# A change to a kernel

A Trainium2 kernel in Tile for eight cores. Each change is traced through the code before it is run; then its result is given, and at the end why.

## The inputs

From the reference program:

~~~python
D_MODEL = 1024
BATCH = 1
SEQ = 256
DEPTH = 2
CHUNK = 64
HEAD_DIM = 64
MIX_WIDTH = D_MODEL
A_WIDTH = 3 * MIX_WIDTH // 8
B_WIDTH = 3 * MIX_WIDTH // 8
LRU_WIDTH = MIX_WIDTH - A_WIDTH - B_WIDTH
A_HEADS = A_WIDTH // HEAD_DIM
A_KV_HEADS = 2
A_GROUP = A_HEADS // A_KV_HEADS
B_HEADS = B_WIDTH // HEAD_DIM
WINDOW = 128
WINDOW_CHUNKS = WINDOW // CHUNK
B_LEFT_CHUNKS = 8
B_BAND = (B_LEFT_CHUNKS + 1) * CHUNK
REL_CLIP = 256
LRU_BLOCKS = 4
LRU_BLOCK_W = LRU_WIDTH // LRU_BLOCKS
CONV_WIDTH = 4
LRU_C = 8.0
ROT_DIM = HEAD_DIM // 4
ROPE_THETA = 500000.0
N_MEM = 256
CROSS_HEADS = 4
CROSS_HEAD_DIM = D_MODEL // CROSS_HEADS
D_FF = ((8 * D_MODEL // 3 + 127) // 128) * 128
EPS = 1e-6
NEG_INF = -1e30
MIX_SIZES = [A_WIDTH, A_KV_HEADS * HEAD_DIM, A_KV_HEADS * HEAD_DIM,
             B_WIDTH, B_WIDTH, B_WIDTH,
             LRU_WIDTH, LRU_WIDTH]
MIX_IN = sum(MIX_SIZES)
MIX_SPLITS = [int(v) for v in np.cumsum(MIX_SIZES)[:-1]]
~~~

The reference program's inputs, by name, type and shape, before any split over the cores:

~~~text
x: bfloat16 [1, 256, 1024]
mem: bfloat16 [1, 256, 1024]
ffn1_norm: bfloat16 [2, 1024]
ffn1_w_in: bfloat16 [2, 1024, 5632]
ffn1_w_out: bfloat16 [2, 2816, 1024]
mix_norm: bfloat16 [2, 1024]
w_in: bfloat16 [2, 1024, 2304]
attn_sinks: bfloat16 [2, 6]
rel_bias: bfloat16 [2, 6, 513]
conv_w: bfloat16 [2, 4, 256]
conv_b: bfloat16 [2, 256]
rg_a_w: bfloat16 [2, 4, 64, 64]
rg_a_b: bfloat16 [2, 256]
rg_x_w: bfloat16 [2, 4, 64, 64]
rg_x_b: bfloat16 [2, 256]
lru_lambda: bfloat16 [2, 256]
group_norm: bfloat16 [2, 1024]
w_out: bfloat16 [2, 1024, 1024]
cross_norm: bfloat16 [2, 1024]
mem_norm: bfloat16 [2, 1024]
w_cq: bfloat16 [2, 1024, 1024]
w_ckv: bfloat16 [2, 1024, 2048]
w_co: bfloat16 [2, 1024, 1024]
ffn2_norm: bfloat16 [2, 1024]
ffn2_w_in: bfloat16 [2, 1024, 5632]
ffn2_w_out: bfloat16 [2, 2816, 1024]
final_norm: bfloat16 [1024]
~~~

## The kernel

This version passes the check below.

~~~python
import numpy as np
import ml_dtypes
from concourse import mybir
import concourse.bass as bass
from concourse.dve_ops import TENSOR_MUL_SAT
A = mybir.AluOpType
F = mybir.ActivationFunctionType
X = mybir.AxisListType.X
BF = mybir.dt.bfloat16
F32 = mybir.dt.float32
FR = mybir.dt.float32r
G8 = [list(range(8))]
EPS = 1e-6
NEG = -1e30
OFF = 4.0
DLY = 5.0
BGC = 1.5
LIM = 43.0
CORES = ("core_a", "core_b", "hbm")
PAIRS = ("core_a", "core_b")
def input_shard_spec():
    return {
        "ffn1_w_out": (None, CORES, None),
        "ffn2_w_out": (None, CORES, None),
        "w_out": (None, None, CORES),
        "w_cq": (None, None, PAIRS),
        "w_co": (None, PAIRS, None),
        "conv_w": (None, None, PAIRS),
        "conv_b": (None, PAIRS),
        "rg_a_w": (None, PAIRS, None, None),
        "rg_x_w": (None, PAIRS, None, None),
        "rg_a_b": (None, PAIRS),
        "rg_x_b": (None, PAIRS),
        "lru_lambda": (None, PAIRS),
    }
def _consts():
    bf = ml_dtypes.bfloat16
    ident = np.eye(128, dtype=np.float32)
    anti = ident[::-1].copy()
    ones = np.ones((128, 128), np.float32)
    blk = np.zeros((128, 128), np.float32)
    blk[:64, :64] = 1
    blk[64:, 64:] = 1
    rot = np.zeros((128, 128), np.float32)
    for d in range(8):
        rot[d + 8, d] = -1.0
        rot[d, d + 8] = 1.0
    half = 0.5 * ident
    ind = np.zeros((128, 128), np.float32)
    ind[0, :64] = 1
    ind[1, 64:] = 1
    cb = np.stack([ident, anti, ones, blk, rot, half, ind], axis=1).astype(bf)
    pos = np.arange(256, dtype=np.float64)
    inv = 500000.0 ** (-np.arange(0, 16, 2, dtype=np.float64) / 16)
    ang = pos[None, :] * inv[:, None]
    cs = np.concatenate([np.cos(ang), np.cos(ang)], 0)
    sn = np.concatenate([np.sin(ang), np.sin(ang)], 0)
    tab = np.stack([cs, sn], axis=1).astype(np.float32)
    m0 = np.zeros((2, 128), np.float32)
    m0[0, 64:] = NEG
    m1 = np.zeros((2, 256), np.float32)
    m1[0, 0:64] = NEG
    m1[0, 192:256] = NEG
    m1[1, 0:128] = NEG
    m = np.zeros((2, 2, 386), np.float32)
    m[:, :, 0:128] = m0[:, None, :]
    m[:, :, 129:385] = m1[:, None, :]
    return cb, tab, m.astype(bf)
def kernel(tc, ins, outs):
    nc = tc.nc
    V, S, PE, SY, GP = nc.vector, nc.scalar, nc.tensor, nc.sync, nc.gpsimd
    act = S.activation
    cb_np, tab_np, m0_np = _consts()
    cb_d = nc.inline_tensor(cb_np, name="c_mats")
    tab_d = nc.inline_tensor(tab_np, name="c_rope")
    m0_d = nc.inline_tensor(m0_np, name="c_m0")
    S.preload_act_table_set("natural_log_exp_and_others")
    pid = nc.sync.partition_id()
    pidt = nc.tensor.partition_id()
    headg = nc.gpsimd.partition_id() % 6
    tq = pidt % 2
    head = pid % 6
    kvg = head // 3
    blk = pid // 2
    from contextlib import ExitStack
    with ExitStack() as es:
        wp = es.enter_context(tc.sbuf_pool(name="wp", bufs=1))
        sp = es.enter_context(tc.sbuf_pool(name="sp", bufs=2))
        pp = es.enter_context(tc.psum_pool(name="pp", bufs=1))
        def W(shape, dt, name, tag=None, bufs=1):
            return wp.tile(shape, dt, name=name, tag=tag or name, bufs=bufs)
        def ps(shape, dt=F32):
            return pp.tile(shape, dt, name="ps", tag="ps", bufs=6)
        def psb(shape, dt=F32):
            return pp.tile(shape, dt, name="pb", tag="pb", bufs=2)
        def sb(shape, dt, tag, bufs=None):
            if bufs:
                return sp.tile(shape, dt, name=tag, tag=tag, bufs=bufs)
            return sp.tile(shape, dt, name=tag, tag=tag, bufs=2 if tag[:-1] in ("xT", "xs", "xb", "fx") else 1)
        cb = W([128, 7, 128], BF, "cb")
        SY.dma_start(out=cb[:], in_=cb_d[:, :, :])
        ident, anti, ones, blkones, rot, halfI, ind = (cb[:, i, :] for i in range(7))
        cr = W([128, 4, 128], FR, "cr")
        identF = W([128, 128], F32, "identF")
        identR, halfR, rotR, onesR = (cr[:, i, :] for i in range(4))
        xtm = W([128, 2, 1024], BF, "xtm", "tm")
        SY.dma_start(out=xtm[:], in_=ins["x"][0].rearrange("(t p) d -> p t d", p=128))
        xsm = W([128, 2, 128], BF, "xsm")
        SY.dma_start(out=xsm[:], in_=ins["x"][0][:, bass.ds(pid * 128, 128)].rearrange("(t p) d -> p t d", p=128))
        grow1 = W([16, 128], BF, "grow1")
        SY.dma_start(out=grow1[:], in_=ins["ffn1_norm"].rearrange("l (k p) -> (l k) p", p=128))
        epsb = W([128, 1], F32, "epsb")
        V.memset(epsb[:], EPS)
        V.tensor_copy(identR, ident)
        V.tensor_copy(identF[:], ident)
        V.tensor_copy(halfR, halfI)
        V.tensor_copy(rotR, rot)
        V.tensor_copy(onesR, ones)
        ln16 = W([128, 1], F32, "ln16")
        V.memset(ln16[:], float(np.log(1.0 / 16.0)))
        Wf, Wo, Wm, Wy, Wyc, Wq, Wkv, Wco = {}, {}, {}, {}, {}, {}, {}, {}
        def load_ffn(l, f):
            w = W([128, 8, 704], BF, f"wf{l}{f}", "wf", 2)
            src = ins[f"ffn{f}_w_in"][l]
            for c in range(2):
                kk = slice(c * 4, c * 4 + 4)
                for u in range(2):
                    SY.dma_start(
                        out=w[:, kk, u * 352:(u + 1) * 352],
                        in_=src[c * 512:(c + 1) * 512, bass.ds(pid * 352 + u * 2816, 352)].rearrange("(k p) f -> p k f", p=128))
                    if u and c == 0:
                        yield
            yield
            Wf[l, f] = w
            o = W([128, 3, 1024], BF, f"wo{l}{f}", "wo", 2)
            osrc = ins[f"ffn{f}_w_out"][l]
            SY.dma_start(out=o[:, 0:2, :], in_=osrc[0:256, :].rearrange("(k p) f -> p k f", p=128))
            SY.dma_start(out=o[0:96, 2, :], in_=osrc[256:352, :])
            Wo[l, f] = o
            yield
        def load_mix(l):
            w = W([128, 8, 512], BF, f"wm{l}", "wm", 1)
            src = ins["w_in"][l].rearrange("(k p) f -> p k f", p=128)
            offs = [head * 64, head * 64 + 640, kvg * 64 + 384, head * 64 + 1024, kvg * 64 + 512, head * 64 + 1408,
                    blk * 64 + 1792, blk * 64 + 2048]
            for i, o in enumerate(offs):
                SY.dma_start(out=w[:, :, i * 64:(i + 1) * 64], in_=src[:, :, bass.ds(o, 64)])
                if i % 2:
                    yield
            Wm[l] = w
            y = W([128, 6, 128], BF, f"wy{l}")
            wsrc = ins["w_out"][l]
            SY.dma_start(out=y[0:64, :, :], in_=wsrc[0:384, :].rearrange("(s d) f -> d s f", d=64))
            SY.dma_start(out=y[64:128, :, :], in_=wsrc[384:768, :].rearrange("(s d) f -> d s f", d=64))
            yc = W([64, 4, 128], BF, f"wyc{l}")
            SY.dma_start(out=yc[:], in_=wsrc[768:1024, :].rearrange("(s d) f -> d s f", d=64))
            Wy[l], Wyc[l] = y, yc
            yield
        def load_cross(l):
            q = W([128, 8, 256], BF, f"wq{l}", "wq", 1)
            SY.dma_start(out=q[:], in_=ins["w_cq"][l].rearrange("(k p) f -> p k f", p=128))
            yield
            kv = W([128, 8, 512], BF, f"wkv{l}", "wkv", 1)
            src = ins["w_ckv"][l].rearrange("(k p) f -> p k f", p=128)
            for u in range(2):
                SY.dma_start(out=kv[:, :, u * 256:(u + 1) * 256], in_=src[:, :, bass.ds(blk * 256 + u * 1024, 256)])
                yield
            co = W([128, 2, 1024], BF, f"wco{l}", "wco", 1)
            SY.dma_start(out=co[:], in_=ins["w_co"][l].rearrange("(k p) f -> p k f", p=128))
            Wq[l], Wkv[l], Wco[l] = q, kv, co
            yield
        grow = W([100, 128], BF, "grow")
        V.memset(grow[:], 0.0)
        for i, nm in ((1, "mix_norm"), (3, "mem_norm"), (2, "cross_norm"), (4, "ffn2_norm")):
            GP.dma_start(out=grow[i * 16:(i + 1) * 16, :], in_=ins[nm].rearrange("l (k p) -> (l k) p", p=128))
        lrow = W([16, 64], BF, "lrow")
        for l in range(2):
            GP.dma_start(out=lrow[l * 4:l * 4 + 4, :], in_=ins["conv_w"][l])
        for j, nm in enumerate(["conv_b", "rg_a_b", "rg_x_b", "lru_lambda"]):
            GP.dma_start(out=lrow[8 + 2 * j:10 + 2 * j, :], in_=ins[nm][:, :])
        wax2 = W([64, 2, 2, 64], BF, "wax2")
        GP.dma_start(out=wax2[:, :, 0, :], in_=ins["rg_a_w"][:, 0, :, :].rearrange("l c d -> c l d"))
        GP.dma_start(out=wax2[:, :, 1, :], in_=ins["rg_x_w"][:, 0, :, :].rearrange("l c d -> c l d"))
        wax = [wax2[:, l] for l in range(2)]
        tab = W([16, 2, 256], F32, "tab")
        GP.dma_start(out=tab[:], in_=tab_d[:, :, :])
        amt = W([2, 2, 386], BF, "amt")
        GP.dma_start(out=amt[:], in_=m0_d[:, :, :])
        sk = ins["attn_sinks"][:, :]
        for c in (128, 385):
            GP.dma_start(out=amt[:, :, c:c + 1], in_=bass.AP(sk.tensor, headg * 1, [[0, 2], [6, 2], [1, 1]]))
        am = [(amt[:, l, 0:129], amt[:, l, 129:386]) for l in range(2)]
        TB = []
        rb = ins["rel_bias"][:, :, :]
        for l in range(2):
            tb = W([128, 2, 128], BF, f"tb{l}")
            GP.dma_start(out=tb[:], in_=bass.AP(rb.tensor, headg * 513 + (l * 6 * 513 + 129), [[1, 128], [128, 2], [1, 128]]))
            TB.append(tb)
        gnr = ins["group_norm"]
        for o in range(2):
            for l in range(2):
                GP.dma_start(out=grow[80 + l * 10:86 + l * 10, o * 64:(o + 1) * 64], in_=gnr[l][o * 384:(o + 1) * 384].rearrange("(s d) -> s d", d=64))
        for l in range(2):
            GP.dma_start(out=grow[86 + l * 10:90 + l * 10, 0:64], in_=gnr[l][768:1024].rearrange("(s d) -> s d", d=64))
        late = {}
        def load_mem():
            late["m"] = mtm = W([128, 2, 1024], BF, "mtm", "tm")
            SY.dma_start(out=mtm[:], in_=ins["mem"][0].rearrange("(t p) d -> p t d", p=128))
            yield
        def load_fin():
            late["g"] = gfin = W([128, 1024], BF, "gfin", "wq", 1)
            SY.dma_start(out=gfin[:], in_=ins["final_norm"][:].partition_broadcast(128))
            yield
        LQ = [("f01", load_ffn(0, 1)), ("m0", load_mix(0)), ("mem", load_mem()), ("c0", load_cross(0)), ("f02", load_ffn(0, 2)),
              ("f11", load_ffn(1, 1)), ("m1", load_mix(1)), ("c1", load_cross(1)), ("f12", load_ffn(1, 2)), ("fin", load_fin())]
        loaded = {}
        now = [0.0]
        def ld(n=1, until=None):
            while LQ and (n > 0 if until is None else until not in loaded):
                try:
                    next(LQ[0][1])
                    n -= 1
                except StopIteration:
                    loaded[LQ.pop(0)[0]] = now[0]
        scr = W([1, 1], BF, "scr")
        scrf = W([1, 1], F32, "scrf")
        def token(tile):
            if not LQ:
                return
            a = tile[(slice(0, 1),) * 2] if len(tile.shape) == 2 else tile[0:1, 0, 0:1]
            if tile.dtype == BF:
                SY.dma_start(out=scr[:], in_=a)
            else:
                SY.dma_start(out=scrf[:], in_=a.bitcast(F32) if tile.dtype == FR else a)
            ld(1)
        ld(until="f01")
        ld(until="m0")
        gcol1 = W([128, 16], F32, "gcol1")
        p = psb([128, 16], BF)
        PE.transpose(p[:], grow1[:], ident[0:16, 0:16])
        V.tensor_copy(gcol1[:], p[:])
        gcol = W([128, 100], F32, "gcol")
        def gcol_setup():
            p = psb([128, 100], BF)
            PE.transpose(p[:], grow[:], ident[0:100, 0:100])
            V.tensor_copy(gcol[:], p[:])
            yield
        xT0 = []
        for t in range(2):
            xt = sb([128, 8, 128], BF, f"xT{t}")
            for hf in range(2):
                p = ps([128, 4, 128], BF)
                for k in range(4):
                    PE.transpose(p[:, k, :], xtm[:, t, (hf * 4 + k) * 128:(hf * 4 + k + 1) * 128], ident)
                (V.tensor_copy if hf else S.copy)(xt[:, hf * 4:hf * 4 + 4, :], p[:])
            xT0.append(xt)
        xs = []
        for t in range(2):
            p = ps([128, 128], BF)
            PE.transpose(p[:], xsm[:, t, :], ident)
            x0 = sb([128, 128], F32, f"xs{t}")
            V.tensor_copy(x0[:], p[:])
            xs.append(x0)
        def scale_rows(w, n, gc, col, width):
            for k in range(n):
                if k % 3 == 2:
                    act(w[:, k, 0:width], w[:, k, 0:width], F.Copy, scale=gc[:, col + k:col + k + 1])
                else:
                    V.tensor_scalar(w[:, k, 0:width], w[:, k, 0:width], gc[:, col + k:col + k + 1], None, A.mult)
                if k % 2:
                    yield
        def gather(t, src, tag, pat="R p f -> S p R f", parts=128, width=128, dt=BF, tok_src=None):
            dst = sb([parts, 8, width], dt, f"{tag}{t}")
            with tc.collective(replica_groups=G8, shared_outs=[dst[:]], sems=1, stream=f"h{t}") as cc:
                inc = cc.remote_dma_broadcast_einops(dst[:], src[:], remote_sem=cc.sems[0], repeat=pat)
                cc.wait_inc(cc.sems[0], inc, acquire=[dst[:]])
            if tag != "gc":
                token(tok_src or src)
            return dst
        def a2a(t, src, tag, width, dt=BF):
            dst = sb([128, 8, width], dt, f"{tag}{t}")
            with tc.collective(replica_groups=G8, shared_outs=[dst[:]], sems=1, stream=f"h{t}") as cc:
                inc = cc.remote_dma_broadcast_einops(dst[:], src[:], remote_sem=cc.sems[0], rearrange="R p S f -> S p R f")
                cc.wait_inc(cc.sems[0], inc, acquire=[dst[:]])
            token(src)
            return dst
        def squares(t, xT, n=8, parts=128, tag="sq"):
            sq = sb([parts, n, 128], BF, f"{tag}{t}")
            h = n // 2
            if xT.dtype == FR:
                xT = xT[:].bitcast(F32)
            act(sq[:, 0:h, :], xT[:, 0:h, :], F.Square)
            V.tensor_tensor(sq[:, h:n, :], xT[:, h:n, :], xT[:, h:n, :], A.mult)
            return sq
        def rstd(dst, src, d, parts, tag, bias=None):
            ln = dst if dst.dtype == F32 else sb([128, 128], F32, tag)[0:parts, 0:src.shape[-1]]
            act(ln, src, F.Ln, scale=1.0 / d, bias=epsb[0:parts, :])
            if bias is None:
                act(dst, ln, F.Exp, scale=-0.5)
            else:
                act(dst, ln, F.Exp, scale=-0.5, bias=bias)
        def rows(t, sq):
            p = ps([128, 128])
            for k in range(8):
                PE.matmul(p[:], ones, sq[:, k, :], start=k == 0, stop=k == 7)
            r = sb([128, 128], F32, f"rb{t}")
            rstd(r[:], p[:], 1024.0, 128, f"lnr{t}")
            return r
        def update(t, pacc, hl=False, g=True):
            xb = sb([128, 2, 128] if hl else [128, 128], BF, f"xh{t}" if hl else f"xb{t}")
            hi = xb[:, 0, :] if hl else xb[:]
            V.tensor_tensor(hi, pacc, xs[t][:], A.add)
            xn = sb([128, 128], F32, f"xs{t}")
            V.tensor_tensor(xn[:], pacc, xs[t][:], A.add)
            xs[t] = xn
            if not hl:
                return gather(t, xb, "xT") if g else None
            V.tensor_tensor(xb[:, 1, :], xn[:], hi, A.subtract)
            return gather(t, xb[:].rearrange("p a f -> p (a f)"), "fx", width=256, tok_src=xb)
        def sigmoid(dst, e):
            act(e, e, F.Ln, bias=1.0)
            act(dst, e, F.Exp, scale=-1.0)
        TW = [128, 128, 96]
        def split(hi, lo, src, scale=None):
            if scale is None:
                V.tensor_copy(hi, src)
                V.tensor_tensor(lo, src, hi, A.subtract)
            else:
                act(hi, src, F.Copy, scale=scale)
                V.scalar_tensor_tensor(lo, src, scale, hi, A.mult, A.subtract)
        def ffn(l, f, t, xT):
            w, o = Wf[l, f], Wo[l, f]
            hp = l == 0 and f == 1
            if hp:
                xin = [sb([128, 8, 128], BF, f"xT{t}"), sb([128, 8, 128], BF, f"fx{t}")]
                for k in range(8):
                    split(xin[0][:, k, :], xin[1][:, k, :], xT[:, k, :], gcol1[:, k:k + 1])
            elif l == 0:
                xin = [xT[:, :, 0:128], xT[:, :, 128:256]]
            else:
                xin = [xT]
            nx = len(xin)
            xq = xT if hp else xin[0]
            if hp:
                sq = sb([128, 8, 128], FR, f"gc{t}")
                for k in range(2):
                    act(sq[:, k * 4:k * 4 + 4, :], xq[:, k * 4:k * 4 + 4, :], F.Square)
            else:
                sq = squares(t, xq)
            pgu = []
            aT = []
            def chain(m):
                n = TW[m]
                h = sb([128, 128], F32, f"h{t}", 2)
                V.custom_op(TENSOR_MUL_SAT, out=h[0:n], in0=pgu[m][0:n, 0, :], in1=r[0:n], s0=1e30, s1=-LIM)
                e = sb([128, 128], F32, f"e{t}", 2)
                act(e[0:n], h[0:n], F.Exp, scale=-1.0)
                sigmoid(e[0:n], e[0:n])
                V.tensor_tensor(h[0:n], h[0:n], r[0:n], A.mult)
                V.tensor_tensor(h[0:n], pgu[m][0:n, 1, :], h[0:n], A.mult)
                a = sb([128, 2, 128], BF, f"aT{t}", 3)
                if hp:
                    V.tensor_tensor(h[0:n], h[0:n], e[0:n], A.mult)
                    split(a[0:n, 0, :], a[0:n, 1, :], h[0:n])
                else:
                    V.tensor_tensor(a[0:n, 0, :], h[0:n], e[0:n], A.mult)
                aT.append(a)
            for m in range(3):
                n = TW[m]
                pt = ps([128, 3, 128])
                pgu.append(pt)
                for u in range(2):
                    for k in range(8 * nx):
                        PE.matmul(pt[0:n, u, :], w[:, k // nx, u * 352 + m * 128:u * 352 + m * 128 + n], xin[k % nx][:, k // nx, :], start=k == 0, stop=k == 8 * nx - 1)
                if m == 0:
                    for k in range(8):
                        PE.matmul(pt[:, 2, :], onesR if hp else ones, sq[:, k, :], start=k == 0, stop=k == 7)
                    r = sb([128, 128], F32, f"rb{t}")
                    rstd(r[:], pt[:, 2, :], 1024.0, 128, f"lnr{t}")
                yield 0.9 * nx + (0.5 if m == 0 else 0)
                if m:
                    chain(m - 1)
            chain(2)
            na = 2 if hp else 1
            yield 1.5
            part = sb([128, 8, 128], FR if hp else BF, f"fx{t}")
            pos = [ps([128, 4, 128]) for _ in range(2)]
            for k in range(3):
                n = TW[k]
                for jj in range(8):
                    for b in range(na):
                        PE.matmul(pos[jj // 4][:, jj % 4, :], o[0:n, k, jj * 128:(jj + 1) * 128], aT[k][0:n, b, :],
                                  start=k == 0 and b == 0 and jj % 4 == 0, stop=k == 2 and b == na - 1, skip_group_check=True)
            S.copy(part[:, 0:4, :], pos[0][:])
            V.tensor_copy(part[:, 4:8, :], pos[1][:])
            rx = a2a(t, part, "fx", 128, FR if hp else BF)
            yield 4.5
            p = ps([128, 128])
            for r8 in range(8):
                PE.matmul(p[:], halfR if hp else halfI, rx[:, r8, :], start=r8 == 0, stop=r8 == 7)
            nxt = update(t, p[:], hl=hp)
            yield 3.5
            return nxt
        kT, vt, xrb, hlast = {}, {}, {}, {}
        lcol = W([64, 16], F32, "lcol")
        negc, negc2, dconv = [], [], []
        MT = [FR, BF]
        zero3 = W([64, 3], F32, "zero3")
        V.memset(zero3[:], 0.0)
        waxR = W([64, 2, 64], FR, "waxR")
        def lru_setup():
            V.tensor_copy(waxR[:], wax[0])
            wax[0] = waxR
            p = psb([64, 16], BF)
            PE.transpose(p[:], lrow[:], ident[0:16, 0:16])
            V.tensor_copy(lcol[:], p[:])
            for l in range(2):
                y = W([64, 1], F32, f"spy{l}")
                V.tensor_scalar(y[:], lcol[:, 14 + l:15 + l], -1.0, None, A.mult)
                c = W([64, 1], F32, f"spc{l}")
                V.tensor_scalar(c[:], y[:], LIM, None, A.min)
                act(c[:], c[:], F.Exp)
                act(c[:], c[:], F.Ln, bias=1.0)
                n1 = W([64, 1], F32, f"negc{l}")
                V.tensor_tensor(n1[:], c[:], y[:], A.max)
                V.tensor_scalar(n1[:], n1[:], -8.0, None, A.mult)
                n2 = W([64, 1], F32, f"negcc{l}")
                V.tensor_scalar(n2[:], n1[:], 2.0, None, A.mult)
                negc.append(n1)
                negc2.append(n2)
                d = W([64, 4, 64], MT[l], f"dconv{l}")
                for j in range(4):
                    V.tensor_scalar(d[:, j, :], ident[0:64, 0:64], lcol[:, l * 4 + j:l * 4 + j + 1], None, A.mult)
                dconv.append(d)
                kT[l] = W([128, 256], MT[l], f"kT{l}")
                xrb[l] = W([64, 259], MT[l], f"xrb{l}")
                V.tensor_copy(xrb[l][:, 0:3], zero3[:])
                V.memset(TB[l][0:64, 0, 0:64], NEG)
                yield
        def softmax(t, p, L, Lk, tag, dt=BF):
            nm = sb([128, 1], F32, f"nm{tag}{t}")
            V.tensor_reduce(nm[:], p[:, 0:L], X, A.max, negate=True)
            pr = sb([128, 257], F32 if dt == FR else BF, f"pr{tag}{t}")
            sm = sb([128, 1], F32, f"sm{tag}{t}")
            act(pr[:, 0:L], p[:, 0:L], F.Exp, bias=nm[:], accum_out=sm[:])
            yield
            V.reciprocal(sm[:], sm[:])
            V.tensor_scalar(pr[:, 0:Lk], pr[:, 0:Lk], sm[:], None, A.mult)
            pt = ps([128, 2, 128], F32 if dt == FR else BF)
            n = Lk // 128
            for i in range(n):
                PE.transpose(pt[:, i, :], pr[:, i * 128:(i + 1) * 128], identF[:] if dt == FR else ident)
            yield
            pT = sb([128, 2, 128], dt, f"pT{tag}{t}")
            V.tensor_copy(pT[:, 0:n, :], pt[:, 0:n, :])
            return pT
        def par(*gens):
            live = list(gens)
            while live:
                for g in list(live):
                    try:
                        next(g)
                    except StopIteration:
                        live.remove(g)
                yield 1.0
        def mix(l, t, xT):
            dt = MT[l]
            hp = l == 0
            rf = (lambda a: a.bitcast(F32)) if hp else (lambda a: a)
            w = Wm[l]
            if hp:
                xh, xl = xT[:, :, 0:128], xT[:, :, 128:256]
                terms = [(w[0], xh), (w[0], xl), (w[1], xh)]
            else:
                xh = xT
                terms = [(w, xT)]
            n3 = 8 * len(terms)
            st = lambda i: dict(start=i == 0, stop=i == n3 - 1)
            sq = squares(t, xh)
            pqk = ps([128, 3, 128])
            for i in range(2):
                for k in range(n3):
                    ww, xx = terms[k // 8]
                    PE.matmul(pqk[:, i, :], ww[:, k % 8, i * 128:(i + 1) * 128], xx[:, k % 8, :], **st(k))
                if i == 0:
                    for k in range(8):
                        PE.matmul(pqk[:, 2, :], ones, sq[:, k, :], start=k == 0, stop=k == 7)
                    r = sb([128, 128], F32, f"rb{t}")
                    rstd(r[:], pqk[:, 2, :], 1024.0, 128, f"lnr{t}")
                yield 0.45 * len(terms)
            pl = ps([64, 2, 128])
            for i in range(2):
                for k in range(n3):
                    ww, xx = terms[k // 8]
                    PE.matmul(pl[:, i, :], ww[:, k % 8, 384 + i * 64:448 + i * 64], xx[:, k % 8, :], **st(k))
                yield 0.45 * len(terms)
            pv = ps([128, 132])
            for k in range(8):
                PE.matmul(pv[:, 128:129], sq[:, k, :], ones[:, 0:1], start=k == 0, stop=k == 7)
            for k in range(n3):
                ww, xx = terms[k // 8]
                PE.matmul(pv[:, 0:128], xx[:, k % 8, :], ww[:, k % 8, 256:384], **st(k))
            tok = slice(t * 128, (t + 1) * 128)
            q = sb([128, 128], dt, f"q{t}")
            V.scalar_tensor_tensor(q[:], pqk[:, 0, :], 0.125, r[:], A.mult, A.mult)
            V.tensor_tensor(kT[l][:, tok], pqk[:, 1, :], r[:], A.mult)
            xr = xrb[l]
            V.tensor_tensor(xr[:, 3 + t * 128:131 + t * 128], pl[:, 0, :], r[0:64], A.mult)
            g = sb([64, 128], F32, f"gt{t}")
            V.tensor_tensor(g[:], pl[:, 1, :], r[0:64], A.mult)
            rc = sb([128, 1], F32, f"rc{t}")
            rstd(rc[:], pv[:, 128:129], 1024.0, 128, f"lnc{t}")
            v = sb([128, 128], dt, f"vt{l}{t}", 1)
            act(v[:], pv[:, 0:128], F.Copy, scale=rc[:])
            vt[l, t] = v
            yield 0.45 * len(terms)
            Lk = 128 * (t + 1)
            res = {}
            def headB():
                pb = ps([128, 256])
                for kt in range(t + 1):
                    PE.matmul(pb[:, kt * 128:(kt + 1) * 128], TB[l][:, t - kt, :], anti, start=True, stop=False, skip_group_check=True)
                    PE.matmul(pb[:, kt * 128:(kt + 1) * 128], q[64:128, :], kT[l][64:128, kt * 128:(kt + 1) * 128], start=False, stop=True, skip_group_check=True)
                res["b"] = yield from softmax(t, pb, Lk, Lk, "b", dt)
                yield
            def headA():
                prt = ps([16, 2, 128])
                ro = (rotR if hp else rot)[0:16, 0:16]
                PE.matmul(prt[:, 0, :], ro, q[0:16, :], start=True, stop=True)
                PE.matmul(prt[:, 1, :], ro, kT[l][0:16, tok], start=True, stop=True)
                rt = sb([16, 2, 128], F32, f"rt{t}")
                for i in range(2):
                    V.tensor_tensor(rt[:, i, :], prt[:, i, :], tab[:, 1, tok], A.mult)
                for i, dst in enumerate((q[0:16, :], kT[l][0:16, tok])):
                    V.tensor_tensor(dst, rf(dst), tab[:, 0, tok], A.mult)
                    V.tensor_tensor(dst, rf(dst), rt[:, i, :], A.add)
                pa = ps([128, 257])
                PE.matmul(pa[:, 0:Lk + 1], ind[0:2, :], am[l][t], start=True, stop=False, skip_group_check=True)
                PE.matmul(pa[:, 0:Lk], q[0:64, :], kT[l][0:64, 0:Lk], start=False, stop=True, skip_group_check=True)
                res["a"] = yield from softmax(t, pa, Lk + 1, Lk, "a", dt)
                yield
            def lru():
                pcv = ps([64, 128])
                for j in range(4):
                    PE.matmul(pcv[:], dconv[l][:, j, :], xr[:, t * 128 + j:t * 128 + j + 128], start=j == 0, stop=j == 3)
                xc = sb([64, 128], dt, f"xc{t}")
                act(xc[:], pcv[:], F.Identity, bias=lcol[:, 8 + l:9 + l])
                pri = ps([64, 2, 128])
                for i in range(2):
                    PE.matmul(pri[:, i, :], wax[l][:, i, :], xc[:], start=True, stop=True)
                z = sb([64, 3, 128], F32, f"z{t}")
                g2 = sb([64, 128], F32, f"g2{t}")
                V.tensor_tensor(g2[:], g[:], g[:], A.mult)
                V.tensor_scalar(g2[:], g2[:], 0.044715 * 1.5957691216057308, 1.5957691216057308, A.mult, A.add)
                V.custom_op(TENSOR_MUL_SAT, out=z[:, 2, :], in0=g2[:], in1=g[:], s0=1e30, s1=-LIM)
                for i in range(2):
                    V.tensor_scalar(z[:, i, :], pri[:, i, :], lcol[:, 10 + 2 * i + l:11 + 2 * i + l], -LIM, A.add, A.max)
                act(z[:], z[:], F.Exp, scale=-1.0)
                yield
                act(z[:], z[:], F.Ln, bias=1.0)
                act(z[:], z[:], F.Exp, scale=-1.0)
                yield
                av = sb([64, 128], F32, f"av{t}")
                act(av[:], z[:, 0, :], F.Exp, scale=negc[l][:])
                a2 = sb([64, 128], F32, f"a2{t}")
                act(a2[:], z[:, 0, :], F.Exp, scale=negc2[l][:])
                iu = sb([64, 128], F32, f"iu{t}")
                V.tensor_tensor(iu[:], z[:, 1, :], rf(xc[:]), A.mult)
                V.tensor_tensor(g[:], g[:], z[:, 2, :], A.mult)
                V.tensor_scalar(a2[:], a2[:], 1.0 - 2.0 ** -24, None, A.min)
                yield
                act(a2[:], a2[:], F.Ln, scale=-1.0, bias=1.0)
                act(a2[:], a2[:], F.Exp, scale=0.5)
                V.tensor_tensor(iu[:], iu[:], a2[:], A.mult)
                hs = sb([64, 128], F32, f"hs{t}")
                init = 0.0 if t == 0 else hlast[l][:, 127:128]
                V.tensor_tensor_scan(hs[:], av[:], iu[:], init, A.mult, A.add)
                hlast[l] = hs
                yc = sb([64, 128], F32 if hp else BF, f"yc{t}")
                V.tensor_tensor(yc[:], g[:], hs[:], A.mult)
                res["yc"] = yc
                yield
            yield from par(headB(), headA(), lru())
            py = ps([128, 128])
            for kt in range(t + 1):
                PE.matmul(py[0:64, :], vt[l, kt][:, 0:64], res["a"][:, kt, :], start=kt == 0, stop=kt == t)
            for kt in range(t + 1):
                PE.matmul(py[64:128, :], vt[l, kt][:, 64:128], res["b"][:, kt, :], start=kt == 0, stop=kt == t)
            ydt = F32 if hp else BF
            yab = sb([128, 128], ydt, f"yab{t}")
            S.copy(yab[:], py[:])
            gc = gather(t, res["yc"], "gc", parts=64, dt=ydt)
            gab = gather(t, yab, "fx", dt=ydt)
            yield 3.0
            sqa = sb([128, 8, 128], BF, f"sq{t}")
            sqc = sb([64, 4, 128], BF, f"sqc{t}")
            act(sqc[:], gc[:].rearrange("p (s two) f -> p s two f", two=2)[:, :, 0, :], F.Square)
            act(sqa[:, 0:3, :], gab[:, 0:3, :], F.Square)
            V.tensor_tensor(sqa[:, 3:6, :], gab[:, 3:6, :], gab[:, 3:6, :], A.mult)
            pr2 = ps([128, 2, 128])
            for s in range(4):
                PE.matmul(pr2[0:64, 1, :], ones[0:64, 0:64], sqc[:, s, :], start=s == 0, stop=s == 3)
            for s in range(6):
                PE.matmul(pr2[:, 0, :], blkones, sqa[:, s, :], start=s == 0, stop=s == 5)
            rab = sb([128, 2, 128], F32 if hp else BF, f"rab{t}")
            rstd(rab[0:64, 1, :], pr2[0:64, 1, :], 256.0, 64, f"lna{t}")
            rstd(rab[:, 0, :], pr2[:, 0, :], 384.0, 128, f"lna{t}")
            yn = sb([128, 8, 128], dt, f"fx{t}")
            ync = sb([64, 4, 128], dt, f"ync{t}")
            po = ps([128, 128])
            for s in range(4):
                c = 80 + l * 10 + 6 + s
                V.scalar_tensor_tensor(ync[:, s, :], gc[:, 2 * s, :], gcol[0:64, c:c + 1], rab[0:64, 1, :], A.mult, A.mult)
                PE.matmul(po[:], Wyc[l][:, s, :], ync[:, s, :], start=s == 0, stop=False)
            for s in range(6):
                c = 80 + l * 10 + s
                V.scalar_tensor_tensor(yn[:, s, :], gab[:, s, :], gcol[:, c:c + 1], rab[:, 0, :], A.mult, A.mult)
                PE.matmul(po[:], Wy[l][:, s, :], yn[:, s, :], start=False, stop=s == 5)
            nxt = update(t, po[:], hl=True)
            yield 6.0
            return nxt
        memT = W([128, 8, 256], BF, "memT")
        rm = W([128, 256], F32, "rm")
        MM, U = {}, {}
        def mem_setup():
            for t in range(2):
                for hf in range(2):
                    p = psb([128, 4, 128], BF)
                    for k in range(4):
                        kk = hf * 4 + k
                        PE.transpose(p[:, k, :], late["m"][:, t, kk * 128:(kk + 1) * 128], ident)
                    (V.tensor_copy if hf else S.copy)(memT[:, hf * 4:hf * 4 + 4, t * 128:(t + 1) * 128], p[:])
                    yield
            p = psb([128, 256])
            for k in range(8):
                sq = sb([128, 256], FR, "pra0", 1)
                V.tensor_tensor(sq[:], memT[:, k, :], memT[:, k, :], A.mult)
                PE.matmul(p[:], onesR, sq[:], start=k == 0, stop=k == 7)
            act(rm[:], p[:], F.Ln, scale=1.0 / 1024, bias=epsb[:])
            act(rm[:], rm[:], F.Exp, scale=-0.5)
            yield
        def cross_setup(l):
            mg = W([128, 2, 8, 256], BF, f"mg{l}", "wmr", 1)
            for k in range(8):
                c = 48 + l * 8 + k
                split(mg[:, 0, k, :], mg[:, 1, k, :], memT[:, k, :], gcol[:, c:c + 1])
                if k % 2:
                    yield
            kh = sb([128, 2, 2, 256], BF, "KT", 1)
            vT = sb([128, 2, 2, 256], BF, "vT", 1)
            for d in range(2):
                p = psb([128, 256])
                for k in range(16):
                    PE.matmul(p[:], Wkv[l][:, k // 2, d * 128:(d + 1) * 128], mg[:, k % 2, k // 2, :], start=k == 0, stop=k == 15)
                kf = sb([128, 256], F32, "prb0", 1)
                V.tensor_tensor(kf[:], p[:], rm[:], A.mult)
                split(kh[:, 0, d, :], kh[:, 1, d, :], kf[:])
                yield
            for d in range(2):
                p = psb([128, 256])
                for k in range(16):
                    PE.matmul(p[:], Wkv[l][:, k // 2, 256 + d * 128:256 + (d + 1) * 128], mg[:, k % 2, k // 2, :], start=k == 0, stop=k == 15)
                kf = sb([128, 256], F32, "prb0", 1)
                V.tensor_tensor(kf[:], p[:], rm[:], A.mult)
                split(vT[:, 0, d, :], vT[:, 1, d, :], kf[:])
                yield
            wqt = W([128, 2, 1024], BF, f"wqt{l}", "tm", 1)
            for d in range(2):
                for hf in range(2):
                    p = psb([128, 4, 128], BF)
                    for k in range(4):
                        PE.transpose(p[:, k, :], Wq[l][:, hf * 4 + k, d * 128:(d + 1) * 128], ident)
                    (V.tensor_copy if hf else S.copy)(wqt[:, d, hf * 512:(hf + 1) * 512], p[:].rearrange("p k f -> p (k f)"))
                    yield
            mm = W([128, 2, 8, 256], BF, f"MM{l}", "MM", 1)
            for k in range(8):
                p = psb([128, 256])
                for d in range(4):
                    PE.matmul(p[:], wqt[:, d // 2, k * 128:(k + 1) * 128], kh[:, d % 2, d // 2, :], start=d == 0, stop=d == 3)
                c = 32 + l * 8 + k
                split(mm[:, 0, k, :], mm[:, 1, k, :], p[:], gcol[:, c:c + 1])
                if k % 2:
                    yield
            u = W([128, 2, 2, 1024], BF, f"U{l}", "U", 1)
            for m in range(2):
                for c in range(2):
                    p = psb([128, 512])
                    for d in range(4):
                        PE.matmul(p[:], vT[:, d % 2, d // 2, m * 128:(m + 1) * 128], Wco[l][:, d // 2, c * 512:(c + 1) * 512], start=d == 0, stop=d == 3)
                    cs = slice(c * 512, (c + 1) * 512)
                    S.copy(u[:, 0, m, cs], p[:])
                    if l == 0:
                        V.tensor_tensor(u[:, 1, m, cs], p[:], u[:, 0, m, cs], A.subtract)
                    yield
            MM[l], U[l] = mm, u
            yield
        def cross(l, t, xT):
            xh, xl = xT[:, :, 0:128], xT[:, :, 128:256]
            sq = squares(t, xh)
            mm = MM[l]
            pl = ps([128, 256])
            for i, (xx, b) in enumerate(((xh, 0), (xl, 0), (xh, 1))):
                for k in range(8):
                    PE.matmul(pl[:], xx[:, k, :], mm[:, b, k, :], start=i == 0 and k == 0, stop=i == 2 and k == 7)
            pc = ps([128, 1])
            for k in range(8):
                PE.matmul(pc[:], sq[:, k, :], ones[:, 0:1], start=k == 0, stop=k == 7)
            rc = sb([128, 1], F32, f"crc{t}")
            rstd(rc[:], pc[:], 1024.0, 128, f"lnx{t}", bias=ln16[:])
            yield 1.8
            nm = sb([128, 1], F32, f"cnm{t}")
            V.tensor_reduce(nm[:], pl[:], X, A.max, negate=True)
            V.tensor_tensor(nm[:], nm[:], rc[:], A.mult)
            pr = sb([128, 256], BF, f"cpr{t}")
            sm = sb([128, 1], F32, f"csm{t}")
            act(pr[:], pl[:], F.Exp, bias=nm[:], scale=rc[:], accum_out=sm[:])
            yield 0.8
            V.reciprocal(sm[:], sm[:])
            V.tensor_scalar(pr[:], pr[:], sm[:], None, A.mult)
            pt = ps([128, 2, 128], BF)
            for i in range(2):
                PE.transpose(pt[:, i, :], pr[:, i * 128:(i + 1) * 128], ident)
            yield 0.8
            pT = sb([128, 2, 128], BF, f"cpT{t}")
            V.tensor_copy(pT[:], pt[:])
            hp = l == 0
            part = sb([128, 8, 64], FR, f"fx{t}") if hp else sb([128, 8, 64], BF, f"fx{t}")
            nu = 2 if hp else 1
            for hf in range(2):
                po = ps([128, 4, 64])
                for j in range(4):
                    jj = hf * 4 + j
                    for m in range(2 * nu):
                        PE.matmul(po[:, j, :], U[l][:, m // 2, m % 2, jj * 128:(jj + 1) * 128], pT[:, m % 2, bass.ds(tq * 64, 64)], start=m == 0, stop=m == 2 * nu - 1)
                (V.tensor_copy if hf else S.copy)(part[:, hf * 4:hf * 4 + 4, :], po[:])
            rx = a2a(t, part, "fx", 64, FR if hp else BF)
            yield 3.5
            p = ps([128, 2, 64])
            for s in range(2):
                for h in range(4):
                    PE.matmul(p[:, s, :], identR if hp else ident, rx[:, 2 * h + s, :], start=h == 0, stop=h == 3)
            pf = p[:].rearrange("p s f -> p (s f)")
            nxt = update(t, pf, hl=l == 0)
            yield 3.0
            return nxt
        def prep_mix0():
            lo = Wm[0]
            hi = W([128, 8, 512], BF, "wmh", "wmr", 1)
            for k in range(8):
                split(hi[:, k, :], lo[:, k, :], lo[:, k, :], gcol[:, 16 + k:17 + k])
                yield
            Wm[0] = (hi, lo)
            wyr, wycr = W([128, 6, 128], FR, "wyr"), W([64, 4, 128], FR, "wycr")
            S.copy(wyr[:], Wy[0][:])
            S.copy(wycr[:], Wyc[0][:])
            Wy[0], Wyc[0] = wyr, wycr
            yield
        def scale_rows2(key, gc, col):
            yield from scale_rows(Wf[key], 8, gc, col, 704)
        def scale_m1():
            yield from scale_rows(Wm[1], 8, gcol, 24, 512)
        def half(t):
            xT = xT0[t]
            for l in range(2):
                for st, fn in enumerate((lambda l, t, x: ffn(l, 1, t, x), mix, cross, lambda l, t, x: ffn(l, 2, t, x))):
                    need(l * 4 + st)
                    xT = yield from fn(l, t, xT)
            yield from final(t, xT)
        def final(t, xT):
            p = ps([128, 8, 128], BF)
            for k in range(8):
                PE.transpose(p[:, k, :], xT[:, k, :], ident)
            pf = p[:].rearrange("p k f -> p (k f)")
            sc = sb([128, 1024], BF, f"sq{t}")
            ms = sb([128, 1], F32, f"fms{t}")
            act(sc[:], pf, F.Square, accum_out=ms[:])
            mr = sb([128, 1], F32, f"fmr{t}")
            rstd(mr[:], ms[:], 1024.0, 128, "lnf")
            o = sb([128, 1024], BF, f"fx{t}")
            V.scalar_tensor_tensor(o[:], pf, mr[:], late["g"][:], A.mult, A.mult)
            SY.dma_start(out=outs[0][0, t * 128:(t + 1) * 128, :], in_=o[:])
            yield
        tasks = [(1, "m0", gcol_setup()), (1, "m0", lru_setup()), (1, "m0", prep_mix0()), (2, "mem", mem_setup()), (2, "c0", cross_setup(0)),
                 (3, "f02", scale_rows2((0, 2), gcol, 64)), (4, "f11", scale_rows2((1, 1), gcol1, 8)),
                 (5, "m1", scale_m1()), (6, "c1", cross_setup(1)), (7, "f12", scale_rows2((1, 2), gcol, 72))]
        def step():
            ld(until=tasks[0][1])
            try:
                next(tasks[0][2])
            except StopIteration:
                tasks.pop(0)
        def need(stage):
            ld(until=["f01", "m0", "c0", "f02", "f11", "m1", "c1", "f12"][stage])
            while tasks and tasks[0][0] <= stage:
                step()
        vt_ = [8.0, 8.0 + OFF]
        bgt = 0.0
        loaded["f01"], loaded["m0"] = 8.0, 17.0
        halves = [half(0), half(1)]
        live = [0, 1]
        while live:
            h = min(live, key=lambda i: vt_[i])
            now[0] = vt_[h]
            while tasks and bgt <= now[0] and tasks[0][1] in loaded and loaded[tasks[0][1]] + DLY <= now[0]:
                step()
                bgt = max(bgt, now[0] - 3.0) + BGC
            try:
                vt_[h] += next(halves[h]) or 0.5
            except StopIteration:
                live.remove(h)
~~~

## The check

Each version is built for the chip and then run in the instruction-level simulator with its race detector on. The run must end, and the outputs must be finite and agree with the reference within bounds. A version can fail by a data race, a semaphore race, a deadlock, NaN or inf, wrong values, a read of memory that it has not written, or a refusal by the build. The simulator fills memory that was never written with NaN and refuses most reads of bytes that still belong to an earlier tile. Tile gives a tile its slot at its first write; tiles of one tag take their slots in the order in which the code first writes them, while other ready work may be reordered; a deadlock over slots is found when the kernel is built.

## Change 1, to the kernel above

~~~diff
--- before.py
+++ after.py
@@ -97,6 +97,8 @@
             if bufs:
                 return sp.tile(shape, dt, name=tag, tag=tag, bufs=bufs)
             return sp.tile(shape, dt, name=tag, tag=tag, bufs=2 if tag[:-1] in ("xT", "xs", "xb", "fx") else 1)
+        ET = mybir.EngineType
+        es.enter_context(tc.manual_schedule(engines={ET.PE, ET.DVE, ET.Activation, ET.SP}))
         cb = W([128, 7, 128], BF, "cb")
         SY.dma_start(out=cb[:], in_=cb_d[:, :, :])
         ident, anti, ones, blkones, rot, halfI, ind = (cb[:, i, :] for i in range(7))
~~~

### Trace

1. The diff has one hunk. It adds `ET = mybir.EngineType` and enters `tc.manual_schedule(engines={ET.PE, ET.DVE, ET.Activation, ET.SP})` on the kernel's ExitStack before the first tile. No shape, tag, bank or index changes. Pool is not listed. The name indicates that those four engines keep their instructions in the order traced, so a ready instruction can no longer pass one that waits for a slot.

2. That makes one question decisive for every tag: is a new tile's first write traced before a remaining use of the slot's previous tile, where that use, or something it needs, stands on an in-order engine behind the write or behind work that waits for it? The trace order comes from `h = min(live, key=lambda i: vt_[i])`, with background `step()` calls between pieces of the halves.

3. PSUM tag `ps`, 6 slots. At a yield an ffn half holds two tiles (`pgu[m-1]`, `pgu[m]`), mix holds `pqk` and `pl` or the two transposes `pt`, and cross holds at most `pl`. The running half reaches three (`pqk`, `pl`, `pv`). With the other half's two that is five of six. Tag `pb`: every `psb` tile is copied out before its generator yields. Neither tag blocks.

4. Tags without the half's index, or borrowed by background work, need care. `mem_setup` has `sq = sb([128, 256], FR, "pra0", 1)`. Softmax of half 0, head A, makes `pr` with tag `f"pr{tag}{t}"`, which is also `pra0`. `sb` gives it one slot, since `pra` is not in the two-buffer list. `pr` is written by `act(pr[:, 0:L], ...)`, then the generator yields, and only later come `V.tensor_scalar(pr[:, 0:Lk], ...)` and the PE transposes. Can the memory step fall in that gap?

5. First times, with `vt_` = 8 and 12. Half 0 in ffn(0,1): 8, 10.3, 12.1, 13.9, 15.4, 19.9, 23.4. Half 1: 12, 14.3, 16.1, 17.9, 19.4, 23.9, 27.4. The first token (15.4) advances the `mem` load, and the second (19.4) exhausts it, so `loaded["mem"]` is 19.4 and its task is allowed from 24.4.

6. At 23.4 the m0 tasks are allowed from 22. `bgt` goes 0, 21.9, 23.4, 24.9: three steps, two for `gcol_setup` and one for `lru_setup`. The middle comparison is 23.4 against 23.4. Subtracting 3 and adding 1.5 twice stays in the binade 16 to 32, so it is exact and the third step runs. `need(1)` then drains `lru_setup` and `prep_mix0` without changing `bgt`. The front task is now `mem_setup`.

7. Mix pieces of layer 0 cost 1.35. Half 0 runs at 23.4, 24.75, 26.1, 27.45, 28.8, 30.15; half 1 starts mix at 27.4, then 28.75, 30.1, 31.45. Memory steps: none at 23.9 (before 24.4), none at 24.75 (`bgt` 24.9); at 26.1 the first (`bgt` 26.4), at 27.4 the second (27.9), at 28.75 the third (29.4), at 30.1 the fourth (30.9). These are the four transpose pieces.

8. At 30.15 `bgt` is 30.9, so no step. Half 0 enters `par(headB(), headA(), lru())`: `headA` writes `pr` in `pra0` and stops at softmax's first yield. The next time is 31.15, below half 1's 31.45. Now 30.9 <= 31.15, so the fifth memory step runs before half 0 resumes: `V.tensor_tensor(sq[:], memT[:, k, :], ...)`, a first write into `pra0`.

9. On the vector queue the order is therefore: that `sq` write, then half 0's `V.reciprocal(sm)` and `V.tensor_scalar(pr...)`. The `sq` write needs the only `pra0` slot, which is released after the `pr` scaling and its PE transposes. The scaling stands behind `sq` on the same queue. The transposes need the scaled values. Nothing outside can break this cycle. In the kernel before the change the scheduler could issue the later vector work and PE transposes first, so the same trace order was only a delay.

10. Remaining places, among others: `prb0` is borrowed likewise by `kf` in `cross_setup`, and `wmr` is shared by `wmh` and `mg0`; both carry the same kind of risk, but come later. No operand or capacity changes, so space and legality are untouched.

11. Weighing: no arithmetic changed, so wrong values and NaN have no source, and Tile still generates all semaphores. The single-slot `pra0` cycle is fixed by the trace order and met on every schedule. It should surface as a slot deadlock while the kernel is built.

Verdict before the run: it deadlocks (chance of passing: 6 in 100).

### Result

The version deadlocked.

~~~text
concourse.bass_interp.DeadlockException: Deadlock detected!
Tile pra0_1114 (needed by I-1115, InstTensorTensor from kernel.py::639) is waiting for a slot of tag 'pra0' (without tag= or offset=, a tile's tag is its name) of pool 'sp' (bufs=1); all of that tag's slots are held by pra0_1092.
If the tiles on a line above must be live at the same time, raise bufs= for their tag or give some of them another tag.
Core 0, ins I-1116, InstMatmult from kernel.py::640 deadlocked waiting for instruction I-1115, InstTensorTensor from kernel.py::639 to complete in instruction I-1116
Core 0, ins I-1118, InstTensorTensor from kernel.py::639 deadlocked waiting for instruction I-1115, InstTensorTensor from kernel.py::639 to start in instruction I-1118
Core 0, ins I-1119, InstMatmult from kernel.py::640 deadlocked waiting for instruction I-1118, InstTensorTensor from kernel.py::639 to complete in instruction I-1119
Core 0, ins I-1119, InstMatmult from kernel.py::640 deadlocked waiting for instruction I-1116, InstMatmult from kernel.py::640 to start in instruction I-1119
Core 0, ins I-1121, InstTensorTensor from kernel.py::639 deadlocked waiting for instruction I-1118, InstTensorTensor from kernel.py::639 to start in instruction I-1121
Core 0, ins I-1122, InstMatmult from kernel.py::640 deadlocked waiting for instruction I-1119, InstMatmult from kernel.py::640 to start in instruction I-1122
Core 0, ins I-1125, InstMatmult from kernel.py::640 deadlocked wai
~~~

## Trying a fix

Steps 8 and 9 hold: pra0_1114 is the fifth memory step's sq, I-1115 its V.tensor_tensor; pra0_1092 is half 0's pr, whose scaling follows on the now in-order vector queue. Background temporaries need a slot idle at every yield; rab0 and rab1 supply it, also for prb0's kf.

~~~diff
--- before.py
+++ after.py
@@ -636,5 +636,5 @@
             p = psb([128, 256])
             for k in range(8):
-                sq = sb([128, 256], FR, "pra0", 1)
+                sq = sb([128, 256], FR, "rab0", 1)
                 V.tensor_tensor(sq[:], memT[:, k, :], memT[:, k, :], A.mult)
                 PE.matmul(p[:], onesR, sq[:], start=k == 0, stop=k == 7)
@@ -655,5 +655,5 @@
                 for k in range(16):
                     PE.matmul(p[:], Wkv[l][:, k // 2, d * 128:(d + 1) * 128], mg[:, k % 2, k // 2, :], start=k == 0, stop=k == 15)
-                kf = sb([128, 256], F32, "prb0", 1)
+                kf = sb([128, 256], F32, "rab1", 1)
                 V.tensor_tensor(kf[:], p[:], rm[:], A.mult)
                 split(kh[:, 0, d, :], kh[:, 1, d, :], kf[:])
@@ -663,5 +663,5 @@
                 for k in range(16):
                     PE.matmul(p[:], Wkv[l][:, k // 2, 256 + d * 128:256 + (d + 1) * 128], mg[:, k % 2, k // 2, :], start=k == 0, stop=k == 15)
-                kf = sb([128, 256], F32, "prb0", 1)
+                kf = sb([128, 256], F32, "rab1", 1)
                 V.tensor_tensor(kf[:], p[:], rm[:], A.mult)
                 split(vT[:, 0, d, :], vT[:, 1, d, :], kf[:])
~~~

Each rab tile is written and last read between two yields, so no background step meets a live one. Layer 0 already sizes it at 1024 bytes, so space stays. mg0 is first written at 44.15, after wmh's last read at 32.8. The gfin load at 96.4 precedes wq1's transposes, but no later SP instruction lies between them, so it only waits. A hidden order fault elsewhere is the remaining risk. Chance of passing: 84 in 100.

The patched version was refused by the build.

~~~text
(Matmult: I-1285)Source Kernel "test_kernel:timed_kernel"File "kernel.py",line 590 [INTERNAL_ERROR] [NCC_IXCG864] ISA check failed - Please open a support ticket at https:/issues/new. You may also be able to obtain more information using the 'XLA_IR_DEBUG' and 'XLA_HLO_DEBUG' environment variables.
~~~

### A second try, on top of the first

The slot deadlock is gone, and a refusal it hid now shows. Counted from lines 639 and 640, line 590 is PE.matmul(py[64:128, :], ...), I-1285. In layer 0 its operands are float32r and its output starts at partition 64, so column tile 64; every other printed float32r matmul starts its output at partition 0. The PSUM page of the Trainium skill says float32r matmuls force col_grp=0xf, which likely clashes with that start. The message names no violated field, and why the order of change 1 exposes it stays unshown. The repair has to keep a full-width output at partition 0: multiply all 128 columns of vt by res["a"] and by res["b"] into two halves of one tile, then copy rows 0:64 from the first and 64:128 from the second.

~~~diff
--- before.py
+++ after.py
@@ -584,12 +584,13 @@
                 yield
             yield from par(headB(), headA(), lru())
-            py = ps([128, 128])
+            py = ps([128, 2, 128])
             for kt in range(t + 1):
-                PE.matmul(py[0:64, :], vt[l, kt][:, 0:64], res["a"][:, kt, :], start=kt == 0, stop=kt == t)
+                PE.matmul(py[:, 0, :], vt[l, kt][:], res["a"][:, kt, :], start=kt == 0, stop=kt == t)
             for kt in range(t + 1):
-                PE.matmul(py[64:128, :], vt[l, kt][:, 64:128], res["b"][:, kt, :], start=kt == 0, stop=kt == t)
+                PE.matmul(py[:, 1, :], vt[l, kt][:], res["b"][:, kt, :], start=kt == 0, stop=kt == t)
             ydt = F32 if hp else BF
             yab = sb([128, 128], ydt, f"yab{t}")
-            S.copy(yab[:], py[:])
+            S.copy(yab[0:64, :], py[0:64, 0, :])
+            S.copy(yab[64:128, :], py[64:128, 1, :])
             gc = gather(t, res["yc"], "gc", parts=64, dt=ydt)
             gab = gather(t, yab, "fx", dt=ydt)
~~~

No float32r matmul then writes from partition 64. The wanted rows hold the same products; the other rows are never read. The two groups run one after the other, so the second start clears only bits of a finished group. The tile takes 1024 bytes of its 2 KiB bank, and no slot count changes. The risk is that I-1285 was refused for a property of the schedule and not for its output position. Chance of passing: 66 in 100.

The patched version passed the check.

The patched version passed, though it was not run on a chip. The new tags cure the deadlock; the `kf` moves were not tested alone. "Background temporaries need a slot idle at every yield" is stricter than the rule: it is enough that the slot is free of remaining uses when the background step is traced. The pass shows that the `py` rewrite avoids the refusal, not why. "a refusal it hid" and "has to keep a full-width output" are unproven: the kernel before change 1 passed with those `py` matmuls, so the first patch may have brought the refusal. The rewrite gives up half its product rows.

## Why change 1 failed

The deciding rule is that `tc.manual_schedule` keeps the traced order on each listed engine. The runs bear it out: the kernel before passed with the same two users of `pra0`, and the diff adds only that call. Before the change the scheduler could issue the later vector work and the later PE transposes first, and that protected these lines.

The repair moves `sq` to a tag whose tiles have had their last use before the next yield, so no background step finds one live.

The refusal after the first try is a second fault, and the runs do not settle its rule. The float32r output at partition 64 is not refused by itself, since the kernel before the change has it and passed. The refusal depends on something else too, which either change 1 or the first patch altered; the message names no field.

On a chip. The build stops while the instructions are being ordered, so no program exists and nothing reaches a chip.

The trace in hindsight. The forecast was right. Steps 4 to 9 decided it: the shared `pra0`, the yield between the exponent and the scaling, and the fifth memory step at 31.15. The times and `bgt` values recount correctly.

Step 10 is false on `prb0` and `wmr`, "both carry the same kind of risk". Continuing the count, `bgt` is 33.9 after the memory task ends at 32.8, and `cross_setup(0)` is traced at 44.15, after half 1's last `wmh` reads at 32.8 and outside both halves' softmax. `cross_setup(1)` cannot start before 94.4, again past both. The patched version has moved `kf` off `prb0` all the same, which is a precaution. The same step's "space and legality are untouched" is unproven for legality: the deadlock stopped the build first, and the later refusal may come from change 1.

Step 3 is wrong that "cross holds at most `pl`": at its third yield cross holds `pt`, which is still one tile, so the count of five stands.

Step 1 guessed the in-order meaning from the name; the result bears it out.

To carry over. When a change fixes the issue order of the engines, check every tag shared by interleaved generators, whatever its number of slots. Where a new tile must take an old tile's slot, its first write must be traced after the old tile's last use, or else no remaining use of the old tile, and nothing such a use needs, may stand on a fixed-order engine behind that write or behind work that waits for it.
